# A change to a kernel

A Trainium2 kernel in Tile. Each change is traced through the code before it is run; then its result is given, and at the end why.

## The inputs

From the reference program:

~~~python
D_MODEL = 1024
BATCH = 1
SEQ = 2048
DEPTH = 2
GRID_W = 64
CTX_LEN = 256
HEAD_DIM = 64
A_HEADS = 4
A_KV_HEADS = 2
B_HEADS = 4
B_QK_DIM = HEAD_DIM // 2
C_HEADS = 4
NA_KH = 8
NA_KW = 16
S5_GROUPS = 16
S5_GROUP_CH = 16
S5_STATE = 64
S5_DT_MIN = 1e-3
S5_DT_MAX = 1e-1
A_WIDTH = A_HEADS * HEAD_DIM
A_KV_WIDTH = A_KV_HEADS * HEAD_DIM
B_WIDTH = B_HEADS * HEAD_DIM
C_WIDTH = C_HEADS * HEAD_DIM
S5_WIDTH = S5_GROUPS * S5_GROUP_CH
MIX_WIDTH = A_WIDTH + B_WIDTH + C_WIDTH + S5_WIDTH
IN_SIZES = (A_WIDTH, A_KV_WIDTH, A_KV_WIDTH, A_WIDTH,
            B_WIDTH, B_WIDTH, B_WIDTH, B_WIDTH,
            C_WIDTH, C_WIDTH, C_WIDTH, C_WIDTH,
            S5_WIDTH, S5_WIDTH)
IN_WIDTH = sum(IN_SIZES)
IN_SPLITS = tuple(int(s) for s in np.cumsum(IN_SIZES)[:-1])
Q_BLOCK = 128
ROPE_BASE = 10000.0
RMS_EPS = 1e-6
LN_EPS = 1e-5
DEEPNORM_ALPHA = (2 * DEPTH) ** 0.25
DEEPNORM_BETA = (8 * DEPTH) ** -0.25
kernel_name = "hybrid_parallel_heads_dit_block"
~~~

The reference program's inputs, by name, type and shape:

~~~text
x: float32 [1, 2048, 1024]
c: float32 [1, 1024]
ctx: float32 [1, 256, 1024]
c_ctx: float32 [1024]
w_ada: float32 [2, 1024, 3072]
b_ada: float32 [2, 3072]
w_in: float32 [2, 1024, 3328]
w_out: float32 [2, 1024, 1024]
ln_g: float32 [2, 1024]
ln_b: float32 [2, 1024]
qn_g: float32 [2, 64]
kn_g: float32 [2, 64]
lam_q1: float32 [2, 32]
lam_k1: float32 [2, 32]
lam_q2: float32 [2, 32]
lam_k2: float32 [2, 32]
subln_g: float32 [2, 64]
na_rpb: float32 [2, 4, 15, 31]
s5_a_re: float32 [2, 2, 16, 64]
s5_a_im: float32 [2, 2, 16, 64]
s5_log_dt: float32 [2, 2, 16]
s5_b_re: float32 [2, 2, 16, 64, 16]
s5_b_im: float32 [2, 2, 16, 64, 16]
s5_c_re: float32 [2, 2, 16, 16, 64]
s5_c_im: float32 [2, 2, 16, 16, 64]
s5_d: float32 [2, 256]
w_glu: float32 [2, 256, 512]
~~~

## The kernel

This version passes the check below. Parts that the changes do not touch are left out, as marked.

~~~python
import math
from contextlib import ExitStack, contextmanager
import numpy as np
import concourse.bass as bass
import concourse.tile as tile
from concourse import mybir
F32 = mybir.dt.float32
F32R = mybir.dt.float32r
I32 = mybir.dt.int32
AF = mybir.ActivationFunctionType
OP = mybir.AluOpType
AX = mybir.AxisListType
D = 1024
NK = D // 128
NLAT = 16
NCTX = 2
NT = NLAT + NCTX
DEPTH = 2
KEYS = NT * 128
ALPHA = (2 * DEPTH) ** 0.25
# ... lines 21 to 23 left out
LCH = 16
# ... lines 25 to 28 left out
def ap_of(t, dims, offset=0):
# ... lines 30 to 34 left out
class Beside:
    def __init__(self, prev, per):
        self.prev, self.per, self.sub = prev, per, []
        self.free, self.w, self.mm, self.read, self.keys = False, False, False, False, False
        self.wait, self.end = [None] * 5, [False] * 5
    def step(self, i):
        while not self.end[i]:
            if self.wait[i] is not None:
                if not self.wait[i]():
                    return False
                self.wait[i] = None
            try:
                self.wait[i] = next(self.streams[i])
            except StopIteration:
                self.end[i] = True
                return False
            if self.wait[i] is None:
                return True
        return False
class Fill:
    def __init__(self):
        self.q, self.t, self.light, self.draining, self.merged = [], 0, False, False, False
    def go(self, *streams):
        while self.q and all(self.q[0].end):
            self.q.pop(0)
        return any(s.step(i) for s in self.q[:1 if self.draining else 2] for i in streams)
    def pe(self, n=1):
        for _ in range(n):
            self.go(0)
    def act(self):
        self.go(1, 3)
    def dve(self):
        for s in self.q[:2]:
            while s.sub:
                s.sub.pop(0)()
        self.go(2)
    def keys(self, per=2):
        if self.q and not self.q[0].keys and self.q[0].per <= per:
            self.q[0].step(4)
    def keys_copy(self):
        if self.q and self.q[0].keys:
            self.q[0].step(4)
    def drain(self, s):
        self.draining = True
        while not all(s.end):
# ... lines 80 to 83 left out
            self.keys()
# ... lines 85 to 88 left out
class Net:
    def __init__(self, tc, io, outer):
        self.tc, self.nc, self.io, self.es = tc, tc.nc, io, outer
    def pool(self, es, name, bufs=1, space=None):
        kw = {} if space is None else {"space": space}
        if space is None:
            kw["reuse_waits"] = "tile"
        return es.enter_context(self.tc.tile_pool(name=name, bufs=bufs, **kw))
    def consts(self):
        nc, io = self.nc, self.io
        c = self.c = self.pool(self.es, "consts")
        self.dram = self.pool(self.es, "scratch", space=bass.MemoryType.DRAM)
        self.psum = self.pool(self.es, "psum", space=bass.MemoryType.PSUM)
        jp = c.tile([128, 128], I32, name="jp")
        nc.gpsimd.iota(jp, pattern=[[1, 128]], base=0, channel_multiplier=-1)
        self.ident = c.tile([128, 128], F32, name="ident")
        nc.vector.tensor_scalar(self.ident, jp, 0.0, None, op0=OP.is_equal)
# ... lines 106 to 110 left out
        nc.vector.tensor_add(self.fold, self.ident[:, 0:64], self.ident[:, 64:128])
        self.half = c.tile([128, 64], F32, name="half")
        nc.vector.memset(self.half, 0.5)
        self.two = c.tile([128, 64], F32, name="two")
        nc.vector.memset(self.two, 2.0)
        self.mod = [c.tile([128, 24, 2], F32, name=f"mod{l}") for l in range(DEPTH)]
        self.bT = [c.tile([128, 24], F32, name=f"bT{l}") for l in range(DEPTH)]
        for l in range(DEPTH):
            nc.sync.dma_start(self.bT[l], io["b_ada_t"][l])
        self.coef = [c.tile([128, 2, 2, 16], F32, name=f"coef{l}") for l in range(DEPTH)]
        self.cs = c.tile([128, NK, 2], F32, name="cs")
        cc = c.tile([128, NK, 2], F32, name="cc")
        nc.sync.dma_start(cc, io["cc"])
        th = c.tile([128, NK, 2], F32, name="th")
        nc.scalar.activation(th, cc, AF.Tanh, scale=0.5)
        nc.vector.scalar_tensor_tensor(self.cs, th, 1.0, cc, op0=OP.add, op1=OP.mult)
        nc.vector.tensor_scalar(self.cs, self.cs, 0.5, None, op0=OP.mult)
        dr = self.dram
        self.hT = {(l, t): dr.tile([128, NK, 128], F32, name=f"hT{l}_{t}") for l in range(DEPTH) for t in range(NT)}
        self.x1 = {t: dr.tile([128, D], F32, name=f"x1_{t}") for t in range(NT)}
        self.dg = {t: dr.tile([128, 256], F32, name=f"dg_{t}") for t in range(NT)}
        self.y = {(l, t): dr.tile([128, D], F32, name=f"y{l}_{t}")
                  for l in range(DEPTH) for t in range(NT if l == 0 else NLAT)}
    @contextmanager
    def stage(self):
        with self.tc.tile_pool(name="st", bufs=1, space=bass.MemoryType.PSUM, reuse_waits="tile") as self.st:
            yield
    def ps_s(self, i, cols=512):
        return self.st.tile([128, cols], F32, name=("sx", "sy", "sz")[i])
    def ps_r(self, cols=512):
        return self.st.tile([128, cols], F32, name="s", bufs=3)
    def ps_d(self, cols=512):
        return self.st.tile([128, cols], F32, name="d", bufs=2)
    def ps_tr(self, cols=512):
        return self.psum.tile([128, cols], F32, name="tr")
    def ps_pj(self, cols=512):
# ... lines 147 to 162 stand in the diff
        j = int(t >= NLAT)
        for k in range(NK):
            if k % 2 == 0:
                nc.vector.tensor_scalar(dst[:, k, :], src[k], sc[:, k, j:j + 1], sh[:, k, j:j + 1],
                                        op0=OP.mult, op1=OP.add)
            else:
                nc.scalar.activation(dst[:, k, :], src[k], AF.Identity, bias=sh[:, k, j:j + 1],
                                     scale=sc[:, k, j:j + 1])
    def split(self, h, solo, later=None):
        nc = self.nc
        H = self.hp.tile([128, NK, 128], F32R, name="hH", bufs=2)
        L = self.hp.tile([128, NK, 128], F32R, name="hL", bufs=2)
        nc.scalar.activation(H, h, AF.Copy)
        a = 3 if solo else NK
        nc.gpsimd.tensor_tensor(L[:, :a], h[:, :a], H[:, :a], op=OP.subtract)
        rest = lambda: nc.vector.tensor_tensor(L[:, a:], h[:, a:], H[:, a:], op=OP.subtract)
        if solo:
            later.append(rest) if later is not None else rest()
        return H, L
    def load_w(self, p, src, segs, ncols, width):
        nc = self.nc
        WH, WL = [], []
        for k in range(NK):
            self.split_w(p, self.load_wk(p, src, segs, width, k), ncols, width, k, WH, WL, nc.vector)
        return WH, WL
    def load_wk(self, p, src, segs, width, k, name="wst"):
        st = p.tile([128, width], F32, name=name, bufs=2 if name == "wst" else 1)
        o = 0
        for c0, n in segs:
            self.nc.sync.dma_start(st[:, o:o + n], src[k * 128:(k + 1) * 128, c0:c0 + n])
            o += n
        return st
    def split_w(self, p, st, ncols, width, k, WH, WL, eng):
        nc = self.nc
        wh = p.tile([128, width], F32R, name=f"WH{k}")
        if eng is nc.gpsimd:
            eng.tensor_copy(wh[:, :ncols], st[:, :ncols])
        else:
            nc.scalar.activation(wh[:, :ncols], st[:, :ncols], AF.Copy)
# ... lines 202 to 205 left out
    def mm3(self, ps, H, L, WH, WL, c0, c1):
        for k in range(NK):
            self.mm3k(ps, H, L, WH, WL, c0, c1, k)
    def mm3k(self, ps, H, L, WH, WL, c0, c1, k):
# ... lines 210 to 212 left out
        nc.tensor.matmul(ps, L[:, k, :], WH[k][:, c0:c1], start=False, stop=(k == NK - 1))
# ... lines 214 to 216 left out
    def load_h(self, l, t, first=False):
        h = self.hp.tile([128, NK, 128], F32, name="hT", bufs=2)
        self.nc.sync.dma_start(h, self.io["xT"][t] if first else self.hT[l, t])
        return h
    def sweep(self, l, segs, cols, ctx_cols, epi, first=False, solo=False):
        nc = self.nc
        ncols = sum(n for _, n in segs)
        WH, WL = self.load_w(self.wp, self.io["w_in"][l], segs, ncols, 384)
        self.ps_k = self.ps_pj
        late = ()
        for t, (c0, c1) in self.sweep_tiles(l, cols, ctx_cols):
            h = self.load_h(l, t, first)
            if first:
                self.modulate(l, t, h, [h[:, k, :] for k in range(NK)])
                nc.sync.dma_start(self.hT[l, t], h)
            H, L = self.split(h, solo)
            ps = self.ps_r() if solo else self.ps_pj()
# ... lines 234 to 242 left out
    def sweep_beside(self, prev, F, l, segs, cols, ctx_cols, epi, begin):
        ncols = sum(n for _, n in segs)
        tiles = self.sweep_tiles(l, cols, ctx_cols)
# ... lines 246 to 248 left out
        WH, WL, split, es, at = [], [], {}, {}, {}
        S = Beside(prev, per)
# ... lines 251 to 254 left out
        def pe():
            yield lambda: S.prev is None or S.prev.read
            for n, ts in enumerate(groups):
                c0, c1 = ts[0][1]
                yield lambda: (n < 1 or ("read", n - 1) in at) and n * per in split
                ps = self.ps_pj(ncols * len(ts))
                for i, (t, _) in enumerate(ts):
                    yield lambda: n * per + i in split and not S.sub
                    H, L = split.pop(n * per + i)
                    for k in range(NK):
                        if n == 0 and i == 0:
                            yield weights(k)
                        self.mm3k(ps[:, i * ncols + c0:i * ncols + c1], H, L, WH, WL, c0, c1, k)
                        if k == NK - 1:
                            at["mm", n * per + i] = F.t
                            if i == len(ts) - 1:
                                S.mm = n == N - 1
                                es[n] = epi([t for t, _ in ts], ps)
                        yield None
        def load():
            yield lambda: ("wl", 1) in at and (S.prev is None or S.prev.mm)
            for j in range(len(tiles)):
                yield lambda: j < 2 or ("mm", j - 2) in at
                split[j] = self.split(self.load_h(l, tiles[j][0]), F.light, S.sub)
                yield None
        def act():
            st = {}
            def fetch(k):
                if k < NK:
                    third = k % 3 == 2
                    st[k] = self.load_wk(self.ap if third else self.wp, self.io["w_in"][l], segs, 384, k,
                                         "wst3" if third else "wst")
                    at["w", k] = F.t
            yield lambda: S.prev is None or S.prev.w
            for k in range(3):
                fetch(k)
            yield lambda: S.prev is None or S.prev.mm
            for k in range(NK):
                yield since("w", k)
                self.split_w(self.wp, st.pop(k), ncols, 384, k, WH, WL, self.nc.gpsimd)
                fetch(k + 3)
                S.w = k == NK - 1
                at["wl", k] = F.t
                yield None
            yield lambda: S.free
            begin()
            for n in range(N):
                yield lambda: n in es and (n < 2 or ("ks", n - 2) in at)
                x = None
                while x != "dve":
                    x = next(es[n])
                    if ("read", n) not in at:
                        at["read", n] = F.t
                        S.read = n == N - 1
                    if x == "dve":
                        at["act", n] = F.t
                    yield None
# ... lines 312 to 321 left out
        def keys():
            for n in range(N):
                yield since("ks", n)
                next(es[n])
                S.keys = True
                at["kt", n] = F.t
                yield None
                for _ in es.pop(n):
                    pass
                S.keys = False
                yield None
        S.streams = pe(), act(), dve(), load(), keys()
        return S
    def gate_tanh(self, src, gain=None):
        nc = self.nc
        th = self.ep.tile([128, int(np.prod(src.shape[1:]))], F32, name="gth")
        if len(src.shape) > 2:
            th = th.rearrange("p (t c) -> p t c", t=src.shape[1])
        nc.scalar.activation(th, src, AF.Tanh, scale=0.5)
        if gain is not None:
            if len(src.shape) > 2:
                gain = gain[:, None, :].to_broadcast(list(src.shape))
            nc.gpsimd.tensor_tensor(src, src, gain, op=OP.mult)
        return th
    def gates(self, dst, src, th):
        self.nc.vector.scalar_tensor_tensor(dst, th, 1.0, src, op0=OP.add, op1=OP.mult)
# ... lines 348 to 365 left out
    def proj_a(self, l, kv, run):
        nc, io = self.nc, self.io
        nq = NT if l == 0 else NLAT
        U = dict(col=128 * kv)
        def begin():
            u = self.ua
            U["v"] = u.tile([128, NT, 64], F32, name="a_v")
            U["q"], U["gt"] = (u.tile([128, nq, 128], F32, name=n) for n in ("a_q", "a_gt"))
            U["kst"] = u.tile([128, KEYS], F32R, name="a_kst")
            U["k2"] = k2 = u.tile([128, KEYS], F32R, name="a_k2")
            nc.vector.memset(k2[64:65, :].bitcast(F32), 1.0)
            U["gain"] = gain = self.ep.tile([128, 192], F32, name="gain", bufs=1)
            nc.sync.dma_start(gain, io["qk_gain"][l][None, :].to_broadcast([128, 192]))
        def epi(ts, ps):
            v, q, gt, kst, k2, gain = (U[n] for n in ("v", "q", "gt", "kst", "k2", "gain"))
# ... lines 381 to 387 left out
            nc.scalar.activation(pe[:, c0:c1], ps[:, c0:c1], AF.Copy)
            nc.scalar.activation(v[:, t, :], ps[:, 320:384], AF.Copy)
# ... lines 390 to 402 left out
            if t < NLAT:
                tab = e.tile([128, 2, 64], F32, name="tab")
                nc.sync.dma_start(tab, io["rope_a"][t])
                x = self.rope(None, x, 3, tab, 2, 16)
            if full:
                nc.gpsimd.tensor_tensor(q[:, t, :].rearrange("p (h d) -> p h d", d=64),
                                        x[:, :128].rearrange("p (h d) -> p h d", d=64),
                                        rs[:, :2, None].to_broadcast([128, 2, 64]), op=OP.mult)
            k = e.tile([128, 64], F32, name="kf", bufs=1)
            nc.gpsimd.tensor_tensor(k, x[:, 128:], rs[:, nh - 1:nh].to_broadcast([128, 64]), op=OP.mult)
# ... lines 413 to 419 left out
            tr = self.ps_k(128)
            nc.tensor.transpose(tr, ks.rearrange("p a b -> p (a b)"), self.ident)
            yield
            s = slice(t * 128, (t + 1) * 128)
            nc.scalar.activation(kst[:, s], tr, AF.Copy)
            nc.scalar.activation(k2[0:64, s], tr[0:64], AF.Copy)
        return U, run(l, [(128 * kv, 128), (256 + 64 * kv, 64), (512 + 128 * kv, 128), (384 + 64 * kv, 64)], (0, 384),
                      (128, 384), epi, begin)
    def proj_b(self, l, h, run):
        nc, io = self.nc, self.io
        nq = NT if l == 0 else NLAT
        U = dict(kind="b", maps=2, col=256 + 64 * h, kst=lambda m: U["k"][:, m, :])
        def begin():
            U["k"] = self.ub.tile([128, 2, KEYS], F32R, name="b_kst")
            U["q"] = self.ub.tile([128, nq, 64], F32, name="b_q")
            U["v"], U["gt"] = self.slot(nq)
        def epi(ts, ps):
            v, q, gt, kst = (U[n] for n in ("v", "q", "gt", "k"))
# ... lines 438 to 443 left out
            if full:
                nc.scalar.activation(pe[:, :, :64], ps[:, :, :64], AF.Copy, scale=32 ** -0.5)
            nc.scalar.activation(pe[:, :, 64:c1], ps[:, :, 64:c1], AF.Copy)
            nc.scalar.activation(v[:, t:t + n, :], ps[:, :, 192:256], AF.Copy)
# ... lines 448 to 452 left out
            if t < NLAT:
                tab = e.tile([128, 2, 2, 32], F32, name="tab")[:, :n]
                nc.sync.dma_start(tab, io["rope_b"][t:t + n].rearrange("t p a w -> p t a w"))
# ... lines 456 to 465 left out
            k4 = k.rearrange("p t (h d) -> p (t h) d", d=32)[:, :, None, :].to_broadcast([128, 2 * n, 2, 32])
# ... lines 467 to 470 left out
            tr = self.ps_k(n * 256).rearrange("p (m t c) -> p m t c", m=2, t=n)
            for i in range(n):
                for m in range(2):
                    nc.tensor.transpose(tr[:, m, i], ks[:, i, m], self.ident)
            yield
            nc.scalar.activation(kst[:, :, t * 128:(t + n) * 128], tr.rearrange("p m t c -> p m (t c)"), AF.Copy)
        return U, run(l, [(b0 + 64 * h, 64) for b0 in (768, 1024, 1536, 1280)], (0, 256), (64, 256), epi, begin)
    def proj_c(self, l, h, s, run):
        nc, io = self.nc, self.io
        nq = NT if l == 0 else NLAT
        U = dict(kind="c", maps=1, col=512 + 64 * h, kst=lambda m: U["k"])
        def begin():
            U["v"], U["gt"] = self.slot(nq)
            if s == "a":
                U["k"] = self.uc.tile([128, KEYS], F32R, name="c_kst")
                U["q"] = self.uc.tile([128, nq, 64], F32, name="c_q")
            else:
                U["k"] = self.ub.tile([128, 2, KEYS], F32R, name="b_kst")[:, 0]
                U["q"] = self.ub.tile([128, nq, 64], F32, name="b_q")
            bias = self.uc.tile([128, 25, 64], F32, name="bias" + s)
            U["bias"], U["bin"] = bias, bin_ = bias[:, 0:16], bias[:, 16:25]
            nc.sync.dma_start(bias, io["rpb"][l][:, h])
            cm = self.ep.tile([128, 64], F32, name="cmk", bufs=1)
            nc.sync.dma_start(cm, io["cmask"])
            nc.gpsimd.tensor_tensor(bias, bias, cm[:, None, :].to_broadcast([128, 16, 64]), op=OP.add)
            nc.gpsimd.tensor_copy(bin_, bias[:, 3:12, :])
            nc.gpsimd.memset(bin_[0:64, 8, :], -BIG)
            nc.gpsimd.memset(bin_[64:128, 0, :], -BIG)
        def epi(ts, ps):
            v, q, gt, kst = (U[n] for n in ("v", "q", "gt", "k"))
# ... lines 501 to 506 left out
            if full:
                nc.scalar.activation(q[:, t:t + n, :], ps[:, :, :64], AF.Copy, scale=0.125)
            nc.scalar.activation(pe[:, :, 64:c1], ps[:, :, 64:c1], AF.Copy)
            nc.scalar.activation(v[:, t:t + n, :], ps[:, :, 192:256], AF.Copy)
# ... lines 511 to 521 left out
            tr = self.ps_k(n * 128)
            for i in range(n):
                nc.tensor.transpose(tr[:, i * 128:(i + 1) * 128], ks[:, i].rearrange("p a b -> p (a b)"), self.ident)
            yield
            nc.scalar.activation(kst[:, t * 128:(t + n) * 128], tr, AF.Copy)
        return U, run(l, [(b0 + 64 * h, 64) for b0 in (1792, 2048, 2560, 2304)], (0, 256), (64, 256), epi, begin)
    def attend_a(self, l, G):
# ... lines 529 to 534 left out
        def maxima(b):
# ... lines 536 to 539 left out
            def first(i):
                qv = q[:, ts[i], :].rearrange("p (h d) -> p h d", h=2)
                xh = p.tile([128, 2, 2, 64], F32, name="qn", bufs=4)
                xl = p.tile([128, 2, 65], F32, name="xl")
                nc.gpsimd.tensor_tensor(xh.bitcast(F32R), qv[:, :, None, :].to_broadcast([128, 2, 2, 64]),
                                        self.one[:, :, None, None].to_broadcast([128, 2, 2, 64]), op=OP.mult)
                nc.gpsimd.tensor_tensor(xl[:, :, 0:64], qv, xh[:, :, 0, :], op=OP.subtract)
                tr = self.ps_tr(256)
                for h in range(2):
                    nc.tensor.transpose(tr[:, h * 128:(h + 1) * 128], xh[:, h].rearrange("p a b -> p (a b)"),
                                        self.ident)
                nc.scalar.activation(Q[0][:, :, i * 128:(i + 1) * 128], tr.rearrange("p (h n) -> p h n", h=2), AF.Copy)
                X.append(xl)
            def last(i):
                tr = self.ps_tr(256)
                for h in range(2):
                    nc.tensor.transpose(tr[:65, h * 128:(h + 1) * 128], X[i][:, h, :], self.ident)
                nc.scalar.activation(Q[1][0:65, :, i * 128:(i + 1) * 128], tr[0:65].rearrange("p (h n) -> p h n", h=2),
                                     AF.Copy)
            first(0)
            yield
            for i in range(len(ts)):
                if i + 1 < len(ts):
                    first(i + 1)
                for h in range(2):
# ... lines 565 to 567 left out
                    for j, (k0, wk) in enumerate(runs):
# ... lines 569 to 578 left out
        def finish(ts, acc, ends, w):
            lp = self.ps_tr(w)
            for h in range(2):
                for e, src in enumerate(ends):
                    nc.tensor.matmul(lp[h * 64:(h + 1) * 64, :], self.two, src[:, h, :w], start=(e == 0),
# ... lines 584 to 589 left out
            tr = self.ps_tr(w)
            n = len(ts)
            for i in range(n):
                nc.tensor.transpose(tr[:, i * 128:(i + 1) * 128], yT[:, i * 128:(i + 1) * 128], self.ident)
            yo = p.tile([128, 4, 128], F32, name="PT", bufs=7)
            nc.vector.tensor_tensor(yo[:, :n], tr.rearrange("p (n d) -> p n d", d=128), gt[:, ts[0]:ts[0] + n, :],
                                    op=OP.mult)
            for i, t in enumerate(ts):
                nc.sync.dma_start(self.y[l, t][:, G["col"]:G["col"] + 128], yo[:, i])
        with self.tc.manual_schedule(engines=ORDERED):
            for _ in maxima(0):
                pass
            done = None
            for b, ts in enumerate(blocks):
# ... lines 604 to 606 left out
                Q = Qs.pop(b)
                ahead = maxima(b + 1) if b + 1 < len(blocks) else iter(())
# ... lines 609 to 619 left out
                def value(x):
                    PT = PTs.pop(x)
# ... lines 622 to 632 left out
                for x in range(n):
                    score(x)
                    if x == 1 and done:
                        for _ in done:
                            pass
                        done = None
                    if x:
                        if acc is None:
# ... lines 641 to 648 left out
                if done:
                    for _ in done:
                        pass
                done = finish(ts, acc, sums, w)
                next(done)
            for _ in done:
# ... lines 655 to 667 left out
    def attend(self, l, G, F):
# ... lines 669 to 674 left out
        def prep_q(ts):
            for t in ts:
                x = pre[t] = p.tile([128, 2, 128], F32, name="qn", bufs=4)
                if maps == 1:
                    xv = x.rearrange("p r (s d) -> p r s d", s=2)
                    src = G["q"][:, t, None, :].to_broadcast([128, 2, 64])
                    hi, lo = xv[:, 0], xv[:, 1]
                    one = self.one[:, :, None].to_broadcast([128, 2, 64])
                else:
                    xv = x.rearrange("p m (r s d) -> p m r s d", r=2, s=2)
                    src = G["q"][:, t, :].rearrange("p (m d) -> p m d", m=2)[:, :, None, :].to_broadcast([128, 2, 2, 32])
                    hi, lo = xv[:, :, :, 0, :], xv[:, :, :, 1, :]
                    one = self.one[:, :, None, None].to_broadcast([128, 2, 2, 32])
                nc.gpsimd.tensor_tensor(hi.bitcast(F32R), src, one, op=OP.mult)
                nc.gpsimd.tensor_tensor(lo, src, hi, op=OP.subtract)
        def prep(ts):
            tr = self.ps_tr(256 * len(ts))
            q2 = p.tile([128, 2, 2, 128], F32R, name="qs")
            for i, t in enumerate(ts):
                x = pre.pop(t)
                for m in range(2):
                    nc.tensor.transpose(tr[:, (i * 2 + m) * 128:(i * 2 + m + 1) * 128], x[:, m, :], self.ident)
                qs[t] = q2[:, i]
            nc.scalar.activation(q2[:, :len(ts)].rearrange("p a m n -> p (a m n)"), tr, AF.Copy)
        def scores(t, m, part=None):
# ... lines 700 to 702 left out
            for j, (s, c, o0, k0, w) in enumerate(r["mm"]):
                if part in (None, c):
                    for x, lt in enumerate(r["ops"]):
                        nc.tensor.matmul(s[:, o0:o0 + w], lt, r["ks"][:, k0:k0 + w], start=(x == 0),
                                         stop=(x == len(r["ops"]) - 1))
        def begin(t, m):
# ... lines 709 to 716 left out
            else:
# ... lines 718 to 722 left out
                for j, w in enumerate((1024, 512, 768) if ncol > 1024 else (ncol,)):
# ... lines 724 to 726 left out
            for k0, w in runs:
                c = next(j for j, x in enumerate(tiles) if x[1] <= o < x[2])
# ... lines 729 to 732 left out
        def maxes(t, m):
            r = R[t, m]
            tiles, ncol, sm = r.pop("tiles"), r["ncol"], r["sm"]
            mx, nm = sm[:, 0:5], sm[:, 5:6]
            if kind == "c" and t < NLAT:
# ... lines 738 to 740 left out
                bias = G["bin"] if 2 <= t <= 13 else G["bias"][:, {0: 7, 1: 5, 14: 3, 15: 1}[t]:][:, :8, :]
                nc.vector.tensor_tensor_reduce(sb[:, :nw], s[:, :nw], bias.rearrange("p a b -> p (a b)"), scale=1.0,
# ... lines 743 to 745 left out
            else:
                for j, (s, _, _) in enumerate(tiles):
# ... lines 748 to 756 left out
        def exp(t, m, j):
            r = R[t, m]
            if j < r["n"]:
                src, a, b = r["exps"][j]
                nc.scalar.activation(r["P"](a, b), src, AF.Exp, bias=r["sm"][:, 5:6], accum_out=r["sm"][:, 6 + j:7 + j])
# ... lines 762 to 786 left out
        def trans(t, g):
# ... lines 788 to 791 left out
            tr = r["tr", g] = self.ps_tr() if maps == 2 or g == 0 or t == steps[-1] else self.ps_s(2)
            for j, (kt, c, w) in enumerate(grp):
                nc.tensor.transpose(tr[:w, j * 128:(j + 1) * 128], r["P"](c, c + w), self.ident)
        def evac(t, g):
# ... lines 796 to 800 left out
            tr = r.pop(("tr", g))
# ... lines 802 to 805 left out
            for w, x, y in spans:
                nc.scalar.activation(PT[:w, x:y], tr[:w, x * 128:y * 128].rearrange("p (a b) -> p a b", b=128), AF.Copy)
        def pv(t, g):
# ... lines 809 to 813 left out
            PT = R[t, 0].pop(("PT", g))
            for j, (kt, c, w) in enumerate(grp):
# ... lines 816 to 819 left out
        def ycopy(t):
            ys = R[t, 0]["ys"] = p.tile([128, 128], F32, name="ys")
            nc.scalar.activation(ys, acc.pop(t), AF.Copy)
# ... lines 823 to 826 left out
        def norm(t):
            r = R[t, 0]
            yy = p.tile([128, 64], F32, name="yy")
            nc.scalar.activation(yy, r["y"], AF.Copy, scale=r["sm"][:, 12:13])
# ... lines 831 to 836 left out
        def finish(t):
            r = R.pop((t, 0))
            R.pop((t, 1), None)
# ... lines 840 to 861 left out
        for i in range(n + (3 if maps == 2 else 2)):
            if maps == 2:
# ... lines 864 to 924 left out
                if i % 2:
                    F.keys()
# ... lines 927 to 932 left out
                if i % 2 == 0:
                    F.keys(1)
# ... lines 935 to 939 left out
            else:
# ... lines 941 to 975 left out
                F.keys()
# ... lines 977 to 982 left out
    def b_consts(self, l):
        nc, io = self.nc, self.io
# ... lines 985 to 987 left out
        nc.sync.dma_start(lv, io["lam"][l][None].to_broadcast([128, 4, 32]))
# ... lines 989 to 998 left out
        nc.sync.dma_start(self.sub, io["subln"][l][None, :].to_broadcast([128, 64]))
        nc.vector.tensor_scalar(self.sub, self.sub, 0.5 * (1.0 - lam_init), None, op0=OP.mult)
    def s5_prep(self, l):
        nc, io, dr = self.nc, self.io, self.dram
# ... lines 1003 to 1008 left out
        with ExitStack() as es:
# ... lines 1010 to 1015 left out
            nc.sync.dma_start(a, io["s5_a"][l])
            ldt = T()
            nc.sync.dma_start(ldt, io["s5_dt"][l])
            b = T((128, 2, 16, 16))
            nc.sync.dma_start(b, io["s5_b"][l])
            c = T((128, 2, 16, 16))
            nc.sync.dma_start(c, io["s5_c"][l])
            dsk = T((16, 16))
            nc.sync.dma_start(dsk, io["s5_dT"][l])
# ... lines 1025 to 1030 left out
            def horner(r, cs):
                q = T()
                v.tensor_scalar(q, r, cs[-1], None, op0=OP.mult)
                for ck in reversed(cs[:-1]):
# ... lines 1035 to 1054 left out
            def sincos(x):
                n = rnd(x, 1.0 / (2.0 * math.pi))
                c1 = 6.28125
                c2 = float(np.float32(round((2 * math.pi - c1) * 2 ** 22) / 2 ** 22))
                c3 = 2 * math.pi - c1 - c2
                r = T()
                v.scalar_tensor_tensor(r, n, -c1, x, op0=OP.mult, op1=OP.add)
                v.scalar_tensor_tensor(r, n, -c2, r, op0=OP.mult, op1=OP.add)
                v.scalar_tensor_tensor(r, n, -c3, r, op0=OP.mult, op1=OP.add)
# ... lines 1064 to 1115 left out
            bc = lambda x: x[:, :, None].to_broadcast([128, 16, 16])
            cmul(bb[:, 0], bb[:, 1], bc(rr), bc(ri), b[:, 0], b[:, 1], (128, 16, 16))
            for m in (1, 2, 4, 8):
                n = m
                o = [pw[:, i, m + 1:2 * m + 1] for i in range(2)]
                f = lambda i: pw[:, i, m:m + 1].to_broadcast([128, n, 16])
# ... lines 1122 to 1135 left out
            v.tensor_tensor(di, self.ident[:16, None, :16].to_broadcast([16, 16, 16]),
                            dsk[:, :, None].to_broadcast([16, 16, 16]), op=OP.mult)
            cni = T((128, 16, 16))
            v.tensor_scalar(cni, c[:, 1], -1.0, None, op0=OP.mult)
            for g in range(NG):
                E = p.tile([128, 2, 16, 16], F32, name="E", bufs=2)
                Fm = p.tile([128, 2, 16, 16], F32, name="Fm", bufs=2)
                for dst, tab, x, neg in ((E, pwa, bb, False), (Fm, pwc, c, True)):
                    w = [tab[:, i, :, g, None].to_broadcast([128, 16, 16]) for i in range(2)]
                    y = [x[:, i, g, None, :].to_broadcast([128, 16, 16]) for i in range(2)]
# ... lines 1146 to 1156 left out
                tr = self.ps_d()
                for hf in range(2):
                    for i in range(2):
                        o = (hf * 2 + i) * 128
                        nc.tensor.transpose(tr[:, o:o + 128], E[:, i, hf * 8:(hf + 1) * 8, :], self.ident)
                bm = p.tile([128, 2, 2, 128], F32, name="bm", bufs=2)
                nc.scalar.activation(bm.rearrange("p a b n -> p (a b n)"), tr, AF.Copy)
# ... lines 1164 to 1175 left out
                nc.scalar.activation(kf[:, 256:496], kp[0][:16, 0:240], AF.Copy)
                nc.scalar.activation(kf[:, 0:240], kp[1][:16, 0:240], AF.Copy)
# ... lines 1178 to 1182 left out
    def proj_d(self, l):
# ... lines 1184 to 1186 left out
        def epi(ts, ps):
            t, = ts
            u = self.ep.tile([128, 256], F32, name="ks")
            nc.scalar.activation(u, ps[:, :256], AF.Copy)
            yield "pe"
            tr = self.ps_k(256)
            for i in range(2):
                nc.tensor.transpose(tr[:, i * 128:(i + 1) * 128], u[:, i * 128:(i + 1) * 128], self.ident)
            c0 = CCH + 8 * t if t < NLAT else 8 * (t - NLAT)
            for i in range(2):
                src = ap_of(tr, [[-1, LCH], [LCH, 8]], offset=i * 128 + LCH - 1)
                nc.vector.tensor_copy(uT[i][:, :, c0:c0 + 8], src)
# ... lines 1199 to 1212 left out
    def scan(self, l, p, B):
# ... lines 1214 to 1224 left out
        while m < SEG:
            f = [pw[:, i, m:m + 1].to_broadcast([128, m, 16]) for i in range(2)]
            a = [pw[:, i, 1:m + 1] for i in range(2)]
            t = [flat[:, i * 128:i * 128 + m * 16].rearrange("p (k g) -> p k g", g=16) for i in range(4)]
            for i, (x, y) in enumerate(((0, 0), (1, 1), (0, 1), (1, 0))):
# ... lines 1230 to 1250 left out
        for k in range(SEG):
            Xn, t, s = tiles(NS, k)
            step(X, Xn, t, s, cf, seg(k), NS)
            nc.scalar.activation(seg(k), X[:, 0:2], AF.Copy)
# ... lines 1255 to 1259 left out
        v.tensor_copy(ce[:, 0], pw[:, 0:1, SEG].to_broadcast([128, 2, 16]))
# ... lines 1261 to 1264 left out
        for g in range(NS):
            nc.scalar.activation(C[:, :, g], X[:, 0:2, 0], AF.Copy)
# ... lines 1267 to 1271 left out
        for g in range(1, NS, n):
            bc = lambda x: ap_of(pw, [[0, n], [16, SEG], [1, 16]], offset=x * (SEG + 1) * 16)
            cc = lambda x: ap_of(C, [[16, n], [0, SEG], [1, 16]], offset=(x * NS + g) * 16)
            for q, (x, y, op) in enumerate((((0, 0), (1, 1), OP.subtract), ((0, 1), (1, 0), OP.add))):
# ... lines 1276 to 1282 left out
    def group_d(self, l):
        nc, io, dr = self.nc, self.io, self.dram
# ... lines 1285 to 1288 left out
        with ExitStack() as es:
            p = self.pool(es, "sp", bufs=2)
            B = p.tile([128, NCH, 2, 16], F32, name="big0", bufs=1)
            def load_u(g):
                u = p.tile([128, 2, NCH], F32, name="U")
                nc.sync.dma_start(u, ud[g].rearrange("(h s) c n -> (s c) h n", h=2))
                return u
            for g in range(NG):
# ... lines 1297 to 1306 left out
                for i in range(2):
                    nc.scalar.activation(B[0:64, :, i, g], ps[0:64, i * NCH:(i + 1) * NCH], AF.Copy)
# ... lines 1309 to 1315 left out
            for q in range(2):
                nc.scalar.activation(Xn[0:64, q], B[0:64, :, q, :].rearrange("p n g -> p g n"), AF.Copy)
# ... lines 1318 to 1345 left out
            for g in range(NG):
                i, j = divmod(g, 8)
                src = gd[g].rearrange("h (t c) n -> c h t n", c=16)
                nc.sync.dma_start(GT[j * 16:(j + 1) * 16, i].rearrange("p (h t) n -> p h t n", h=2), src)
            GS = p.tile([128, 2, NCH, LCH], F32, name="big1", bufs=1)
            nc.scalar.activation(GS[:, 0], GT[:, 0].rearrange("p t c -> p c t"), AF.Copy)
            v.tensor_copy(GS[:, 1], GT[:, 1].rearrange("p t c -> p c t"))
            wg = p.tile([128, 2, 512], F32, name="wg", bufs=1)
            nc.sync.dma_start(wg, io["w_glu"][l].rearrange("(i p) n -> p i n", p=128))
            v.tensor_scalar(wg, wg, 0.125, None, op0=OP.mult)
            for t in range(nq):
                c0 = CCH + 8 * t if t < NLAT else 8 * (t - NLAT)
                gs = p.tile([128, 256], F32, name="U")
# ... lines 1359 to 1368 left out
    def out_proj(self, l):
        nc, io = self.nc, self.io
        with ExitStack() as es:
# ... lines 1372 to 1375 left out
            nc.sync.dma_start(lg, io["ln_g"][l][None, :].to_broadcast([128, D]))
            lb = wp.tile([128, D], F32, name="lb")
            nc.sync.dma_start(lb, io["ln_b"][l][None, :].to_broadcast([128, D]))
            gate = {}
            for j in range(2 if l == 0 else 1):
                gate[j] = wp.tile([128, D], F32, name=f"gate{j}")
                for a in range(2):
                    ps = self.ps_r()
                    for k in range(4):
                        g = self.mod[l][:, 16 + a * 4 + k, j:j + 1]
                        nc.tensor.matmul(ps[:, k * 128:(k + 1) * 128], g.to_broadcast([128, 128]), self.ident,
                                         start=True, stop=True)
                    nc.scalar.activation(gate[j][:, a * 512:(a + 1) * 512], ps, AF.Copy)
            WH, WL = self.load_w(wp, io["w_out"][l], [(0, D)], D, D)
            if l + 1 < DEPTH:
                self.s5_prep(l + 1)
            late = None
            for n, t in enumerate(tiles):
# ... lines 1394 to 1396 left out
                nc.sync.dma_start(xin, io["xn"][t * 128:(t + 1) * 128, :] if l == 0 else self.x1[t])
                H = p.tile([128, NK, 128], F32R, name="yH")
                L = p.tile([128, NK, 128], F32R, name="yL")
                for a in range(2):
                    tr = self.ps_tr()
                    for k in range(4):
                        nc.tensor.transpose(tr[:, k * 128:(k + 1) * 128], yin[:, (a * 4 + k) * 128:(a * 4 + k + 1) * 128],
                                            self.ident)
                    hv = H[:, a * 4:a * 4 + 4].rearrange("p k n -> p (k n)")
                    nc.scalar.activation(hv, tr, AF.Copy)
                    nc.vector.tensor_sub(L[:, a * 4:a * 4 + 4].rearrange("p k n -> p (k n)"), tr, hv)
# ... lines 1408 to 1427 left out
                nc.scalar.activation(zn, z, AF.Identity, bias=mv[:, 3:4], scale=mv[:, 2:3])
                nc.gpsimd.tensor_tensor(zn, zn, lg, op=OP.mult)
                nc.vector.tensor_add(zn, zn, lb)
                if l == DEPTH - 1:
                    nc.sync.dma_start(io["out"][t * 128:(t + 1) * 128, :], zn)
                    continue
                nc.sync.dma_start(self.x1[t], zn)
                def late(t=t, zn=zn):
                    hT = p.tile([128, NK, 128], F32, name="hn")
                    src = []
                    for a in range(2):
                        tr = self.ps_pj() if a else self.ps_acc()
                        for k in range(4):
                            nc.tensor.transpose(tr[:, k * 128:(k + 1) * 128],
                                                zn[:, (a * 4 + k) * 128:(a * 4 + k + 1) * 128], self.ident)
                        src += [tr[:, k * 128:(k + 1) * 128] for k in range(4)]
                    self.modulate(l + 1, t, hT, src)
                    nc.sync.dma_start(self.hT[l + 1, t], hT)
            if late:
                late()
    def chain(self, l, units):
        F = Fill()
        old, S = None, None
        with self.stage():
            self.ps_k = self.ps_tr
            with self.tc.manual_schedule(engines=ORDERED | {mybir.EngineType.PE}):
                for i, (G, beside) in enumerate(units):
                    if S is not None:
                        F.drain(S)
                    g = self.attend(l, G(), F)
                    next(g)
                    S = None
                    if beside:
# ... lines 1461 to 1463 left out
                        S = nxt
                        S.free = True
                    if i + 1 < len(units) and units[i + 1][1]:
                        nxt = units[i + 1][1](F, S)
                        F.q.append(nxt)
                    F.merged = True
                    while old is not None:
                        if next(old, None) is None:
# ... lines 1472 to 1475 left out
                    while next(g):
                        pass
                    old = g
                for _ in old:
                    pass
                if S is not None:
                    F.drain(S)
    def run(self):
        self.consts()
        self.binm, self.coutm, self.t0 = {}, {}, {}
        for l in range(DEPTH):
            with ExitStack() as es:
                self.wp = self.pool(es, "wp")
                self.hp = self.pool(es, "hp")
                self.ep = self.pool(es, "ep", bufs=2)
                self.ub = self.pool(es, "ub")
                self.vg = [(self.ub, "0")]
                U = {}
                self.b_consts(l)
                def auto(solo):
                    def run(l, segs, cols, ctx_cols, epi, begin):
                        begin()
                        self.sweep(l, segs, cols, ctx_cols, epi, solo=solo)
                    return run
                def beside(F, prev):
                    return lambda *a: self.sweep_beside(prev, F, *a)
                def proj(u, run, slot="a"):
                    f = {"a": self.proj_a, "b": self.proj_b, "c": self.proj_c}[u[0]]
                    U[u], r = f(l, int(u[1]), slot, run) if u[0] == "c" else f(l, int(u[1]), run)
                    return r
                unit = lambda u, nxt=None, slot="a": (
                    lambda: U[u], (lambda F, prev: proj(nxt, beside(F, prev), slot)) if nxt else None)
                with ExitStack() as es2:
                    self.ua = self.pool(es2, "ua")
# ... lines 1510 to 1516 stand in the diff
                        next(d)
                        self.proj_dg(l)
                        next(d, None)
                        proj("a0", auto(True))
                    self.ap = self.pool(es2, "ap", bufs=2)
                    with self.stage():
                        self.attend_a(l, U["a0"])
                    self.ps_k = self.ps_pj
                    proj("b0", auto(False))
                    self.chain(l, [unit("b0", "a1")])
                    with self.stage():
                        self.attend_a(l, U["a1"])
                    self.ps_k = self.ps_pj
                    proj("b1", auto(False))
                with ExitStack() as es2:
# ... lines 1532 to 1542 stand in the diff
    with ExitStack() as es:
        net = Net(tc, io, es)
        net.run()
def _rope_tables():
    def table(half):
        inv = np.float32(10000.0) ** (-np.arange(half, dtype=np.float32) / np.float32(half))
        tok = np.arange(NLAT * 128)
        out = []
        for pos in (tok // 64, tok % 64):
            ang = pos.astype(np.float32)[:, None] * inv.astype(np.float32)
            out.append((np.cos(ang), np.sin(ang)))
        cos = np.concatenate([np.concatenate([c, c], 1) for c, _ in out], 1)
        sin = np.concatenate([np.concatenate([-s, s], 1) for _, s in out], 1)
        tab = np.stack([cos, sin], 1).astype(np.float32)
        return np.ascontiguousarray(tab.reshape(NLAT, 128, 2, 4 * half))
    return table(16), table(8)
def _arrange(inputs):
    x = {k: np.asarray(v) for k, v in inputs.items()}
    xn = np.ascontiguousarray(np.concatenate([x["x"][0], x["ctx"][0]], 0))
    a = {"xn": xn, "xT": np.ascontiguousarray(xn.reshape(NT, 128, NK, 128).transpose(0, 3, 2, 1))}
    cc = np.stack([x["c"][0], x["c_ctx"]], 1)
    a["cc"] = np.ascontiguousarray(cc.reshape(NK, 128, 2).transpose(1, 0, 2))
    for n in ("w_ada", "w_in", "w_out", "w_glu", "ln_g", "ln_b"):
        a[n] = np.ascontiguousarray(x[n])
    a["b_ada_t"] = np.ascontiguousarray(x["b_ada"].reshape(DEPTH, 24, 128).transpose(0, 2, 1))
    a["qk_gain"] = np.ascontiguousarray(np.concatenate([np.tile(x["qn_g"], (1, 2)), x["kn_g"]], 1))
    a["lam"] = np.ascontiguousarray(np.stack([x["lam_q1"], x["lam_k1"], x["lam_q2"], x["lam_k2"]], 1))
    a["subln"] = np.ascontiguousarray(x["subln_g"])
    a["rope_a"], a["rope_b"] = _rope_tables()
    w = np.arange(64)
    col = np.clip(w[None, :] - w[:, None] + 15, 0, 30)
    row = np.clip(np.arange(16)[None, :] - np.arange(2)[:, None], 0, 14)
    rpb = x["na_rpb"][:, :, row][:, :, :, :, col]
    a["rpb"] = np.ascontiguousarray(rpb.transpose(0, 2, 4, 1, 3, 5).reshape(DEPTH, 128, 4, 16, 64))
    cs = np.clip(w - 8, 0, 48)
    ok = (w[None, :] >= cs[:, None]) & (w[None, :] < cs[:, None] + 16)
    a["cmask"] = np.ascontiguousarray(np.tile(np.where(ok, 0.0, -BIG).astype(np.float32), (2, 1)))
    ab = np.stack([x["s5_a_re"], x["s5_a_im"]], 1)
    a["s5_a"] = np.ascontiguousarray(ab.transpose(0, 2, 4, 1, 3).reshape(DEPTH, 128, 2, 16))
    a["s5_dt"] = np.ascontiguousarray(np.repeat(x["s5_log_dt"], 64, axis=1).reshape(DEPTH, 128, 16))
    b = np.stack([x["s5_b_re"], x["s5_b_im"]], 1)
    a["s5_b"] = np.ascontiguousarray(b.transpose(0, 2, 4, 1, 3, 5).reshape(DEPTH, 128, 2, 16, 16))
    c = np.stack([x["s5_c_re"], x["s5_c_im"]], 1)
    a["s5_c"] = np.ascontiguousarray(c.transpose(0, 2, 5, 1, 3, 4).reshape(DEPTH, 128, 2, 16, 16))
    a["s5_dT"] = np.ascontiguousarray(x["s5_d"].reshape(DEPTH, 16, 16).transpose(0, 2, 1))
    return a
def kernel(**inputs):
# ... lines 1590 to 1593 left out
    io = {k[3:]: nc.dram_tensor(k, v.shape, mybir.dt.from_np(v.dtype), kind="ExternalInput").ap()
          for k, v in arrays.items()}
    io["out"] = nc.dram_tensor("out_0", (NLAT * 128, D), F32, kind="ExternalOutput").ap()
    with tile.TileContext(nc, **TCKW) as tc:
        hybrid_kernel(tc, io)
    r = run_bass_kernel_spmd(nc, [arrays], core_ids=[0])
    return r.results[0]["out_0"].reshape(1, NLAT * 128, D)
~~~

## The check

Each version is built for the chip and then run in the instruction-level simulator with its race detector on. The run must end, and the outputs must be finite and agree with the reference within bounds. A version can fail by a data race, a semaphore race, a deadlock, NaN or inf, wrong values, a read of memory that it has not written, or a refusal by the build. The simulator fills memory that was never written with NaN and refuses most reads of bytes that still belong to an earlier tile. Tile gives a tile its slot at its first write; tiles of one tag take their slots in the order in which the code first writes them, while other ready work may be reordered; a deadlock over slots is found when the kernel is built.

## Change 1, to the kernel above

~~~diff
--- before.py
+++ after.py
@@ -147,16 +147,74 @@
         return self.psum.tile([128, cols], F32, name="pj")
     def ps_acc(self, cols=512):
         return self.st.tile([128, cols], F32, name="acc")
-    def ada(self, l, n0, n1, p, bufs):
-        nc, io = self.nc, self.io
-        for n in range(n0, n1):
-            w = p.tile([128, NK, 128], F32, name="hT", bufs=bufs)
-            nc.sync.dma_start(w, io["w_ada"][l].rearrange("(k p) n -> p k n", p=128)[:, :, n * 128:(n + 1) * 128])
-            ps = self.ps_pj(2)
-            for k in range(NK):
-                nc.tensor.matmul(ps, w[:, k, :], self.cs[:, k, :], start=(k == 0), stop=(k == NK - 1))
-            nc.vector.tensor_scalar(self.mod[l][:, n, :], ps, self.bT[l][:, n:n + 1], float(8 <= n < 16), op0=OP.add,
-                                    op1=OP.add)
+    def ada_w(self, l, c, j, p, bufs):
+        w = p.tile([128, 2, 512], F32, name="hT", bufs=bufs)
+        src = self.io["w_ada"][l].rearrange("(k p) n -> p k n", p=128)
+        self.nc.sync.dma_start(w, src[:, 2 * j:2 * j + 2, c * 512:(c + 1) * 512])
+        return w
+    def ada_mm(self, ps, w, k):
+        self.nc.tensor.matmul(ps, self.cs[:, k, :], w[:, k % 2, :], start=(k == 0), stop=(k == NK - 1))
+    def ada_row(self, ps, row):
+        self.nc.scalar.activation(row, ps, AF.Copy)
+        return row
+    def ada_tr(self, row):
+        tr = self.ps_tr(8)
+        for i in range(4):
+            self.nc.tensor.transpose(tr[:, 2 * i:2 * i + 2], row[:, i * 128:(i + 1) * 128], self.ident[:2, :2])
+        return tr
+    def ada_out(self, l, c, tr):
+        bias = self.bT[l][:, c * 4:c * 4 + 4, None].to_broadcast([128, 4, 2])
+        self.nc.vector.scalar_tensor_tensor(self.mod[l][:, c * 4:c * 4 + 4, :], tr.rearrange("p (n j) -> p n j", j=2),
+                                            float(2 <= c < 4), bias, op0=OP.add, op1=OP.add)
+    def ada(self, l, p):
+        for c in range(4):
+            ps = self.ps_pj()[:2]
+            for j in range(4):
+                w = self.ada_w(l, c, j, p, 3)
+                for k in (2 * j, 2 * j + 1):
+                    self.ada_mm(ps, w, k)
+            self.ada_out(l, c, self.ada_tr(self.ada_row(ps, p.tile([2, 512], F32, name="row", bufs=2))))
+    def ada_beside(self, prev, F, chunks):
+        S = Beside(prev, 1)
+        ws, pss, rows, done = {}, {}, {}, set()
+        jobs = [(c, j) for c in range(len(chunks)) for j in range(4)]
+        def fetch(i):
+            if i < len(jobs):
+                c, j = jobs[i]
+                ws[i] = self.ada_w(*chunks[c], j, self.hp, 2)
+        def pe():
+            yield lambda: S.prev is None or S.prev.read
+            fetch(0)
+            fetch(1)
+            for i, (c, j) in enumerate(jobs):
+                if j == 0:
+                    yield lambda: c < 1 or c - 1 in rows
+                    ps = self.ps_pj()[:2]
+                w = ws.pop(i)
+                for k in (2 * j, 2 * j + 1):
+                    self.ada_mm(ps, w, k)
+                    if k == NK - 1:
+                        pss[c] = ps
+                    if k % 2:
+                        fetch(i + 2)
+                    yield None
+        def act():
+            for c in range(len(chunks)):
+                yield lambda: c in pss and (c < 1 or c - 1 in done)
+                rows[c] = self.ada_row(pss.pop(c), self.ap.tile([2, 512], F32, name="wst3", bufs=1))
+                yield None
+        def keys():
+            for c, (l, n) in enumerate(chunks):
+                yield lambda: c in rows
+                tr = self.ada_tr(rows[c])
+                S.keys = True
+                yield None
+                self.ada_out(l, n, tr)
+                S.keys = False
+                done.add(c)
+                yield None
+        S.streams = pe(), act(), iter(()), iter(()), keys()
+        return S
     def modulate(self, l, t, dst, src):
         nc = self.nc
         sh, sc = self.mod[l][:, 0:8], self.mod[l][:, 8:16]
@@ -1510,7 +1568,7 @@
                     with self.stage():
                         if l == 0:
                             with ExitStack() as es1:
-                                self.ada(0, 0, 16, self.pool(es1, "ad"), 3)
+                                self.ada(0, self.pool(es1, "ad"))
                                 self.s5_prep(0)
                         self.proj_d(l)
                         d = self.group_d(l)
@@ -1532,11 +1590,10 @@
                     self.uc = self.pool(es2, "uc")
                     self.vg = [(self.uc, "1"), (self.uc, "2"), (self.ub, "0")]
                     self.ap = self.pool(es2, "ap", bufs=2)
+                    chunks = [(l, 4), (l, 5)] + [(l + 1, c) for c in range(4) if l + 1 < DEPTH]
                     self.chain(l, [unit("b1", "c0"), unit("c0", "b2"), unit("b2", "c1"), unit("c1", "b3"),
-                                   unit("b3", "c2"), unit("c2", "c3", "b"), unit("c3")])
-                    self.ada(l, 16, 24, self.hp, 2)
-                    if l + 1 < DEPTH:
-                        self.ada(l + 1, 0, 16, self.hp, 2)
+                                   unit("b3", "c2"), unit("c2", "c3", "b"),
+                                   (lambda: U["c3"], lambda F, prev: self.ada_beside(prev, F, chunks))])
             with self.stage():
                 self.out_proj(l)
 def hybrid_kernel(tc, io):
~~~

### Trace

1. Hunks in order.
   - `ada` is replaced by `ada_w`, `ada_mm`, `ada_row`, `ada_tr`, `ada_out`, a new `ada(l, p)` and `ada_beside`. These touch tags `hT`, `row` and `wst3`, PSUM tags `pj` and `tr`, and `self.mod[l]`.
   - The first call becomes `self.ada(0, self.pool(es1, "ad"))`.
   - The two `ada` calls after the chain go. The last unit of the chain gets `ada_beside` with `chunks`.

2. Is the product the same? The matmul now has stationary `self.cs[:, k, :]` [128,2] and moving `w[:, k % 2, :]` [128,512], so the output is [2,512]. That is 2048 bytes per partition, exactly one bank, at partition 0. All operands are F32 in SBUF and the output is in PSUM. Job j loads `src[:, 2*j:2*j+2, ...]`. For j=0, k=0,1 read w planes 0,1; for j=3, k=6,7 read planes 0,1 with `stop` at 7. `start` comes only at k=0. Row m of the result holds condition m for 512 output channels.

3. Is the transpose legal? Input `row[:, i*128:(i+1)*128]` is [2,128], the identity is `self.ident[:2, :2]`, and the output is [128,2] in columns 2i:2i+2 of `tr` (8 columns). Input and identity both start at partition 0, and all is F32. The four transposes share a bank, and each may clear the written bits, but none accumulates, so the data of the earlier ones stays. The Trainium skill says the clear affects bits only.

4. Does `ada_out` place the values right? `tr.rearrange("p (n j) -> p n j", j=2)` gives [128,4,2], where n is the 128-channel block and j the condition. The bias is `[128,4,None]` broadcast to [128,4,2]. The old code added 1 for 8 <= n < 16; chunks c=2,3 cover n=8..15, so `float(2 <= c < 4)` agrees. Only one input is in PSUM, which VectorE allows. The output is SBUF F32.

5. Is every part of `mod` written before its first reader?
   - `ada(0, p)` covers c=0..3, n=0..15 of `mod[0]`, read by `modulate` at layer 0.
   - Layer 0 chunks are (0,4),(0,5),(1,0)..(1,3): the gates of layer 0, read in `out_proj` as `16 + a*4 + k`, and shift and scale of layer 1, read in `late` through `modulate(l + 1, ...)`.
   - Layer 1 chunks are (1,4),(1,5).
   - With `bT` of both layers loaded in `consts`, nothing is missing. `self.chain` ends in `F.drain(S)`, so all chunks are traced before `out_proj`.

6. Solo `ada`: for c=0, `ps_pj` is taken, eight matmuls follow, then row, `tr`, out. c=1 takes `pj` again after the row copy is traced. There are three `hT` slots of 4096 bytes as before, and `row` adds 2 x 2048 bytes. The pool stays open across `s5_prep(0)`; the total there cannot be formed from the printed lines.

7. The `hT` ring beside attention: `[128, 2, 512]` is 4096 bytes, the same as `[128, NK, 128]`, with `bufs=2`. `fetch(0)` and `fetch(1)` come after `S.prev.read`. The previous unit is c3, and its `read` needs its last group traced, which required `not S.sub` and the split of every tile, so no deferred subtraction still reads an old `hT`. Then job 0 ends at k=1 and `fetch(2)` takes its slot; job 22 calls `fetch(24)`, which is outside `len(jobs)`=24 and does nothing. Each load is traced after the last reader of its slot.

8. The `pj` bank: chunk 0 waits on `S.prev.read`. Chunk c>=1 waits on `c - 1 in rows`, set after the ScalarE copy is traced. `ps` in `pe` is rebound only there, and `pss[c] = ps` is stored at k=7. c3's later epilogue parts use `ps_k`, which `chain` sets to `ps_tr`. Whether c3's epilogue reads `ps` after its first yield lies in omitted lines; the passing units use `S.prev.read` for the same hand-over of this bank, and `epi` itself is unchanged.

9. `wst3`: c3 loaded it at k=2 and 5 from `self.ap` with bufs 1, and its splits are traced before its matmuls, hence before `read`. Row c waits for `c - 1 in done`, added after `ada_out`; row c-1's only readers are the transposes traced in the earlier `keys` step. The tag grows from 1536 to 2048 bytes, small growth.

10. Streams: `S.streams` has five generators, as `wait` and `end` expect. The two `iter(())` end on their first step. Can `drain` spin? `keys` steps transpose, then out, then a third step raises `StopIteration` with `S.keys` already False, so `keys()` reaches it. `act` waits on `done`, `keys` on `rows`, `pe` on `rows`: c=0 goes pe, act, keys; c=5 likewise. There is no circular wait. `per` = 1 satisfies both `F.keys()` and `F.keys(1)`.

11. Chain wiring: at i=5, `S` is c3's object and `units[6][1](F, S)` creates the ada object as second in `F.q`. At i=6, c3 is drained, `U["c3"]` exists, ada becomes `S`, and the final `F.drain(S)` finishes it.

12. Suspicion: unlike an ordinary unit, ada does not wait for `S.free`. If c3 ended early within i=5, ada would be `q[0]`, and `keys` could emit transposes into the one `tr` bank with `ada_out` still pending at the unit boundary. `drain(c3)` would then do nothing, and the next attention might write `tr` first. This needs c3's nine key groups to end before the attention of c2 does, and a last `F.keys()` not followed by a copy. The order of `keys_copy` in `attend` and the tail are left out. The printed lines do not show that this state is reached, and it stays as a risk.

13. Within an iteration, the bank is handed over in traced order: transposes at `F.keys()`, read at `keys_copy`. The reader is now VectorE rather than ScalarE, but it is traced at the same point, so following the traced order on each engine yields no cycle. `hT` loads on the sync queue wait for readers of their slots that are already traced.

14. Weighing: values, shapes, coverage and slot hand-overs close. What remains is the `tr` bank at the c2/c3 boundary (a deadlock if met) and small space growth. The riskiest new access is the `pj` write of chunk 0 beside c3's epilogue, closed by `yield lambda: S.prev is None or S.prev.read`. The forecast is a pass.

Verdict before the run: it passes the check (chance of passing: 77 in 100).

### Result

The version passed the check.

## Why change 1 passed

A near version deadlocked:

~~~text
DeadlockException: Deadlock detected!
Tile qn_27893 (needed by I-27894, InstTensorTensor from kernel.py::746) is waiting for a slot of tag 'qn' (without tag= or offset=, a tile's tag is its name) of pool 'ap' (bufs=4); all of that tag's slots are held by qn_27521, qn_27524, qn_27880, qn_27883.
Tile wst3_27601 (needed by I-27602, InstActivation from kernel.py::158) is waiting for a slot of tag 'wst3' (without tag= or offset=, a tile's tag is its name) of pool 'ap' (bufs=1); all of that tag's slots are held by wst3_27534.
[cut]
~~~

From that version to this one:

~~~diff
--- before.py
+++ after.py
@@ -201,5 +201,5 @@
         def act():
             for c in range(len(chunks)):
-                yield lambda: c in pss and (c < 2 or c - 2 in done)
+                yield lambda: c in pss and (c < 1 or c - 1 in done)
                 rows[c] = self.ada_row(pss.pop(c), self.ap.tile([2, 512], F32, name="wst3", bufs=1))
                 yield None
~~~

The fragile place is the tag `wst3` of pool `ap`. `act` in `ada_beside` takes every row from there with `bufs=1` and `ada_row` writes it, while `chain` fixes the instruction order by `manual_schedule`. A row keeps the slot until the four transposes of `ada_tr` have read it.

Here `yield lambda: c in pss and (c < 1 or c - 1 in done)` holds back the activation of row c. `done.add(c)` follows `ada_tr(rows[c])` in `keys`, so the readers of row c-1 are already ordered before row c asks for the slot.

The near version had `c < 2 or c - 2 in done`. Row 1 could be placed while row 0 still had its transposes ahead, a lead of two rows over one slot. Its message shows this: `wst3_27601`, needed by the InstActivation I-27602, waits for a slot held by `wst3_27534`. Likely the blocked activation stood in ScalarE's fixed order before a copy that TensorE needed before it could reach the releasing transposes. The stalled `qn_27893`, with all four `qn` slots held, is likely the same cycle seen from the attention side; the message is cut and does not print the whole cycle.

The deciding rule, that a tile waits for a slot while all of its tag's slots are held, comes from the message; the slot count and order come from the code.

On a chip. No chip run of this version is shown, and a pass in the simulator leaves that open.

The trace in hindsight. The forecast was right. Step 9 decided it: it names the single `wst3` slot, `c - 1 in done` and the transposes as the only readers. It treated this only as safe reuse and did not say that a lead of two rows would deadlock; step 14 then ranked the `pj` bank as the riskiest access instead.

Step 10 is false in "then a third step raises `StopIteration`": each chunk takes two steps, so the end comes at the thirteenth step with six chunks and at the fifth with two.

Steps 8 and 12 rested on left-out lines: the epilogue's reads of `ps`, the group count, and the order of `keys_copy`. The pass settles the `tr` deadlock feared in step 12, the `pj` hand-over and the space doubts of steps 6 and 9 for this build.

To carry over. When work is threaded into a manually ordered schedule, compare how many tiles of a tag its wait conditions let run ahead with that tag's `bufs`, and check that the readers releasing the slot are ordered before the next write.
